# A change to a kernel

A Trainium2 kernel in Tile. Each change is traced through the code before it is run; then its result is given, and at the end why.

## The inputs

From the reference program:

~~~python
D_MODEL = 1024
BATCH = 1
SEQ = 512
DEPTH = 4
N_MIXERS = 3
D_FF = 4 * D_MODEL
Q_BLOCK = 128
ROPE_BASE = 10000.0
EPS = 1e-6
NEG_INF = -1e30
MLA_HEADS = 8
MLA_Q_RANK = 256
MLA_KV_RANK = 128
MLA_NOPE = 128
MLA_ROPE = 64
MLA_V = 128
SB_HEADS = 16
SB_HEAD_DIM = D_MODEL // SB_HEADS
RET_HEADS = 4
RET_KEY_DIM = D_MODEL // RET_HEADS
RET_VAL_DIM = 2 * D_MODEL // RET_HEADS
RET_CHUNK = 128
N_MLA_LAYERS = (DEPTH + 2) // 3
N_SB_LAYERS = (DEPTH + 1) // 3
N_RET_LAYERS = DEPTH // 3
DEPTH_2 = 1
HEAD_DIM = 64
ROPE_DIMS = HEAD_DIM // 4
ROPE_THETA = 500000.0
NORM_EPS = 1e-6
NEG_INF_2 = -1e30
NSA_HEADS = 8
NSA_KV_GROUPS = 2
NSA_Q_PER_KV = NSA_HEADS // NSA_KV_GROUPS
CMP_BLOCK = 32
CMP_STRIDE = 16
CMP_HIDDEN = 256
SLC_BLOCK = 64
SLC_TOPN = 16
FORCE_SCORE = 1e3
WIN = 512
NSA_QBLOCK = 64
DIL_PATTERNS = ((128, 1), (512, 4), (2048, 16))
DIL_GROUPS = len(DIL_PATTERNS)
DIL_HEADS_PER_GROUP = 4
DIL_WIDTH = DIL_HEADS_PER_GROUP * HEAD_DIM
DIL_BLOCK = 128
def setup_inputs(seed=0):
    out = dict(first_inputs(seed))
    for name, value in second_inputs(seed + 1).items():
        if name != "x":
            out[name + "_2"] = value
    return out
def setup_inputs(seed=0):
    import zlib
    import numpy as np
    out = dict(_drawn_inputs(seed))
    spreads = {}
    factors = {'mla_q_norm': 4.087,
     'ret_gn_g': 2.841,
     'norm1_g_2': 5.163,
     'nsa_q_norm_2': 8.0,
     'nsa_k_norm_2': 8.0,
     'cmp_pe_k_2': 8.0,
     'cmp_pe_v_2': 7.553,
     'dil_q_norm_2': 8.0,
     'dil_k_norm_2': 8.0,
     'norm2_g_2': 13.544}
    for name, (base, spread) in spreads.items():
        noise = np.random.default_rng([zlib.crc32(name.encode()), seed]).standard_normal(out[name].shape)
        drawn = base * np.exp(spread * noise) if base else spread * noise
        out[name] = __import__('jax').numpy.asarray(drawn.astype(out[name].dtype))
    for name, factor in factors.items():
        out[name] = (out[name] * factor).astype(out[name].dtype)
    return out
~~~

## The kernel

This version passes the check below. Parts that the changes do not touch are left out, as marked.

~~~python
import math
import numpy as np
import concourse.bass as bass
import concourse.tile as tile
from concourse import mybir
F32 = mybir.dt.float32
F32R = mybir.dt.float32r
BF = mybir.dt.bfloat16
I32 = mybir.dt.int32
U32 = mybir.dt.uint32
AF = mybir.ActivationFunctionType
OP = mybir.AluOpType
AX = mybir.AxisListType
PSUM = bass.MemoryType.PSUM
# ... lines 15 to 20 stand in the diff
TWO_PI_2 = float(np.frombuffer(np.uint32(np.float32(2 * math.pi - 6.28125).view(np.uint32) & 0xFFFFF000).tobytes(), np.float32)[0])
TWO_PI_3 = 2 * math.pi - TWO_PI_1 - TWO_PI_2
MAGIC = 12582912.0
def f32(t):
    return t.bitcast(F32)
def weave(*lists):
    items = []
    for li, l in enumerate(lists):
        for k, f in enumerate(l):
            items.append(((k + 0.5) / len(l), li, k, f))
    for it in sorted(items, key=lambda z: z[:3]):
        it[3]()
# ... lines 33 to 40 left out
class Net:
    def __init__(self, tc, a, out, upto=99):
# ... lines 43 to 45 left out
        self.sct = ["hnat"]
    def mm3(self, out, l, r, start, stop):
        mm = self.nc.tensor.matmul
# ... lines 49 to 54 stand in the diff
            nc.scalar.activation(hi, src, AF.Copy)
        else:
            nc.vector.tensor_copy(hi, src)
        if lo_eng == "dve":
            nc.vector.tensor_sub(lo, src, f32(hi))
        else:
            nc.gpsimd.tensor_sub(lo, src, f32(hi))
# ... lines 62 to 64 left out
            return self.g.tile([128, 1024], F32, tag="mod", bufs=4, name="ug")
        if self.wide and self.sn % 10 in (2, 5, 8):
            return self.g.tile([128, 1024], F32, tag="y", bufs=4, name="uy")
        return self.g.tile([128, 1024], F32, tag="wst", bufs=3, name="wst")
    def wload(self, src, k, n, lo_eng="pool", x=None):
        nc = self.nc
        st = self.stage()
        nc.sync.dma_start(st[:, : k * n], src)
        if x is None:
            self.wn += 1
            x = self.wn % (3 + self.wxn) >= 3
        pool, bufs = (self.wx, self.wxn) if x and self.wxn else (self.g, 3)
        th, tl = ("whi", "wlo") if pool is self.g or self.wtag is None else (self.wtag, self.wtag)
        hi = pool.tile([128, 1024], F32R, tag=th, bufs=bufs if th != tl else 3, name="whi")
        lo = pool.tile([128, 1024], F32R, tag=tl, bufs=bufs if th != tl else 3, name="wlo")
        self.split(hi[:, : k * n], lo[:, : k * n], st[:, : k * n], "act", lo_eng)
        v = lambda t: t[:, : k * n].rearrange("p (k n) -> p k n", k=k)
        return v(hi), v(lo)
    def rstd(self, parts, n, d):
        e = self.nc.vector
        sm = self.g.tile([128, 4, 8], F32, tag="rs", bufs=4, name="rs")
# ... lines 86 to 92 left out
        for _ in range(3):
# ... lines 94 to 100 left out
    def small(self, shape, tag, bufs=4, dt=F32):
        return self.g.tile(shape, dt, tag=tag, bufs=bufs, name=tag)
    def sumsq(self, src, acc, n=1024):
# ... lines 104 to 106 left out
        return self.pp.tile([128, 512], F32, tag="ps", bufs=2, name="ps")
    def tp(self):
        return self.pp.tile([128, 512], F32, tag="tp", bufs=2, name="tp")
    def row_bank(self):
        self.rn += 1
        return self.ps() if self.rn % 2 else self.tp()
    def acc(self):
        return self.pp.tile([128, 512], F32, tag="acc", bufs=4, name="acc")
    def transpose_into(self, src_blocks, hi, lo, bank=None):
        nc = self.nc
        p = self.acc() if bank is None else bank
        n = len(src_blocks)
        for j, s in enumerate(src_blocks):
            nc.tensor.transpose(p[:, j * 128 : (j + 1) * 128], s, self.ident)
        pv = p[:, : n * 128]
        if len(hi.shape) == 3:
            pv = pv.rearrange("p (n c) -> p n c", n=n)
        self.split(hi, lo, pv)
    def setup(self):
        nc, g, a = self.nc, self.g, self.a
        ident = g.tile([128, 128], F32, tag="ident", bufs=1, name="ident")
        nc.sync.dma_start(ident, a["ident"])
        self.ident = ident
        self.identb = g.tile([128, 128], BF, tag="identb", bufs=1, name="identb")
# ... lines 131 to 133 left out
        c = g.tile([128, 1024], F32, tag="hnat", bufs=2, name="c")[:, :8]
# ... lines 135 to 147 left out
        m = g.tile([128, 1024], F32, tag="hnat", bufs=2, name="mtmp")[:, :256].rearrange("p (m c) -> p m c", m=2)
# ... lines 149 to 153 left out
        cs = self.g.tile([128, 1024], F32, tag="mod", bufs=4, name="cs")
        cos, sin = cs[:, :512], cs[:, 512:]
        ia = self.g.tile([128, 1024], F32, tag="hnat", bufs=2, name="ia")
        kr = self.g.tile([128, 1024], F32, tag="hnat", bufs=2, name="kr")
# ... lines 158 to 162 left out
        for t, off, add in ((cos, 0.25, math.pi / 2), (sin, 0.0, 0.0)):
# ... lines 164 to 174 left out
    def ada(self, i, m, first=None):
# ... lines 176 to 179 left out
            row = pool.tile([1, 2, 1024], F32, tag="row", bufs=2, name="row")
# ... lines 181 to 191 left out
            out = g.tile([128, 1024], F32, tag="mod", bufs=4, name="mod")
# ... lines 193 to 201 left out
        acc = g.tile([128, 1024], F32, tag="adacc", bufs=1, name="adacc")
        for k in range(8):
            st = g.tile([128, 1024], F32, tag="wst", bufs=3, name="wst")
# ... lines 205 to 209 left out
        b = g.tile([128, 1024], F32, tag="hnat", bufs=2, name="adb")
        nc.sync.dma_start(b, a["ada_b"][i, m : m + 1, :].to_broadcast([128, 1024]))
        out = g.tile([128, 1024], F32, tag="mod", bufs=4, name="mod")
        gi = {1: 0, 2: 1, 4: 2, 5: 3}.get(m)
        if gi is not None:
            ng = g.tile([128, 1024], F32, tag="ng", bufs=1, name="ng")
# ... lines 216 to 222 left out
        elif m in (2, 5):
# ... lines 224 to 234 left out
            h = self.g.tile([128, 1024], F32, tag="hnat", bufs=2, name="hnat")
# ... lines 236 to 240 left out
        sl = slice(t * 128, t * 128 + 128)
# ... lines 242 to 255 left out
    def mm_nat(self, lhs, unit, nk, evac, tail=8, lo_eng="pool", unit_k=2):
# ... lines 257 to 287 left out
                gl = p.tile([128, 512], F32R, tag="gl", bufs=8, name="gl")
# ... lines 289 to 312 left out
            def mm2(c):
                def lhs(k, t):
                    gh, gl = gs[c * FT + k]
                    sl = slice(t * 128, t * 128 + 128)
                    return gh[:, sl], gl[:, sl]
                def unit(half, u):
                    return a["w2"][i, half, c * (FT // 2) + u]
                def evac(t, half, ps):
                    sl = slice(half * 512, half * 512 + 512)
                    if c == 0:
                        nc.scalar.activation(y[t][:, sl], ps, AF.Copy)
                    else:
                        nc.vector.tensor_add(y[t][:, sl], ps, y[t][:, sl])
                    if c == NCH - 1:
                        self.sumsq(y[t][:, sl], ss[t][:, half : half + 1], 512)
                        nc.gpsimd.tensor_mul(y[t][:, sl], y[t][:, sl], G[0][:, sl])
                        if half == 1:
                            self.post_norm(t, y[t], ss[t])
                            nxt(t)
                self.mm_nat(lhs, unit, FT, evac, tail=8 if c == NCH - 1 else 2)
# ... lines 333 to 341 left out
        uv = self.g.tile([128, 1024], F32, tag="hnat", bufs=2, name="uv")
# ... lines 343 to 347 left out
    def pair(self, pool, tag, bufs, shape=(128, 512)):
        return (pool.tile(list(shape), F32R, tag=tag + "h", bufs=bufs, name=tag + "h"),
                pool.tile(list(shape), F32R, tag=tag + "l", bufs=bufs, name=tag + "l"))
    def mla(self, j, hT, done, mid, cs, ws):
        nc, a, tc = self.nc, self.a, self.tc
        scale = 192.0 ** -0.5
        with tc.tile_pool(name="mla%d" % j, bufs=1) as p:
            self.wx, self.wxn = p, 2
            cos, sin = cs
            gn = self.g.tile([128, 1024], F32, tag="ng", bufs=1, name="gn")
# ... lines 358 to 372 left out
                ln = self.g.tile([128, 1024], F32, tag="hnat", bufs=2, name="ln")
# ... lines 374 to 408 left out
            W, Q, KK, PE_, PR, PS = {}, {}, {}, {}, {}, {}
            def load(hf):
                W[hf] = (self.wload(a["mla_qn"][j, hf], 2, 512), self.wload(a["mla_qp"][j, hf], 4, 256))
            def proj(h):
# ... lines 413 to 425 left out
                def pe_():
                    pq = []
                    w = W[h // 4][1]
                    for s in range(2):
                        ps = self.acc()
                        c0 = (h // 2 % 2) * 128
                        for k in range(2):
                            self.mm3(ps, (w[0][:, 2 * s + k, c0 : c0 + 128], w[1][:, 2 * s + k, c0 : c0 + 128]), (lat[0][:, k], lat[1][:, k]), k == 0, k == 1)
                        pq.append(ps)
                    PR[h // 2] = self.rope_pair(p, pq[0], pq[1], cos, sin)
# ... lines 436 to 453 stand in the diff
            def out(h):
                c0 = (h % 4) * 128
                v = V[h // 4]
                return self.attend(p, PS[h], lambda jj: (v[jj][:, 0, c0 : c0 + 128], v[jj][:, 1, c0 : c0 + 128]), oT[0][:, h], oT[1][:, h])
# ... lines 458 to 481 left out
    def sb(self, j, hT, done, mid):
        nc, a, tc, g = self.nc, self.a, self.tc, self.g
        scale = 64.0 ** -0.5
        with tc.tile_pool(name="sb", bufs=1) as po:
            oTf = po.tile([128, 8, 512], F32, tag="oTf", bufs=1, name="oTf")
            with tc.tile_pool(name="sbi", bufs=1) as p:
                self.wx, self.wxn = p, 1
                one = p.tile([128, 512], BF, tag="one", bufs=1, name="one")
# ... lines 490 to 496 stand in the diff
                        sl = slice(t * 128, t * 128 + 128)
# ... lines 498 to 504 stand in the diff
                    st = {}
# ... lines 506 to 514 left out
                def rows(h):
                    pr = h // 2
                    rs = slice(h % 2 * 64, h % 2 * 64 + 64)
# ... lines 518 to 528 stand in the diff
                        q = p.tile([128, 514], F32, tag="q", bufs=2, name="q")
                        nc.scalar.activation(f[:, :n], ps[:, :n], AF.Sigmoid, scale=-scale)
                        nc.scalar.activation(e, ps[:, :n], AF.Sigmoid, scale=scale)
                        nc.gpsimd.memset(q[:, n : n + 1], 1.0)
                        nc.vector.tensor_tensor_scan(q[:, 0:n][:, ::-1], f[:, :n][:, ::-1], one[:, :n], 1.0, op0=OP.mult, op1=OP.mult)
                        (nc.vector if t % 2 else nc.gpsimd).tensor_mul(e, e, q[:, 1 : n + 1])
# ... lines 535 to 545 stand in the diff
                    if s >= 3:
                        L.append(out(s - 3))
                    if 2 <= s <= 17:
                        L.append(rows(s - 2))
# ... lines 550 to 559 left out
        oT = [self.new_hT()]
# ... lines 561 to 570 left out
    def ret(self, j, hT, done, mid):
        nc, a, tc, g = self.nc, self.a, self.tc, self.g
        with tc.tile_pool(name="ret", bufs=1) as po:
            oTf = po.tile([128, 16, 512], F32, tag="oTf", bufs=1, name="oTf")
            cos, sin = self.rope_tables(1, False)
            with tc.tile_pool(name="reti", bufs=1) as p:
                GD, QK, V, SD, SG = {}, {}, {}, {}, {}
                def consts(h):
                    gd = g.tile([128, 1024], F32, tag="ng", bufs=1, name="gd")
# ... lines 580 to 591 left out
                        u = g.tile([128, 1024], F32, tag="hnat", bufs=2, name="u")
                        v = g.tile([128, 1024], F32, tag="hnat", bufs=2, name="v")
# ... lines 594 to 640 left out
                        sf = g.tile([128, 1024], F32, tag="hnat", bufs=2, name="sf")
# ... lines 642 to 674 left out
            with tc.tile_pool(name="reto", bufs=1) as p2:
                self.out_proj(oTf, 16, lambda half, u: a["ret_out"][j, half, u], done, p2)
    def softmax_row(self, p, ps, t, scale, gate=None):
        n = 128 * (t + 1)
        e = p.tile([128, n], F32, tag="P%d" % t, bufs=2, name="P")
        self.gated_row(e, ps[:, :n], scale, gate)
        return e
    def gated_row(self, e, ps, scale, gate):
        nc = self.nc
        sm = self.small([128, 4], "sm", 6)
        nc.vector.reduce_max(sm[:, 0:1], ps, axis=AX.X)
# ... lines 686 to 721 stand in the diff
    def bcast(self, src, n, tag="mod", bufs=4):
        t = self.g.tile([128, 1024], F32, tag=tag, bufs=bufs, name="bc")
        self.nc.sync.dma_start(t[:, :n], src.to_broadcast([128, n]))
        return t[:, :n]
    def scratch(self):
        self.nn += 1
        if self.nn % 2:
            tag = self.sct[self.nn // 2 % len(self.sct)]
            self.sc = self.g.tile([128, 2, 512], F32, tag=tag, bufs=2 if tag == "hnat" else 1, name="nr")
        return self.sc[:, 1 - self.nn % 2]
    def norm_rope(self, ps, n, gain, cs, np_=128):
# ... lines 733 to 736 left out
        sq, nat = w[:np_, 256 : 256 + n], w[:np_, :n]
# ... lines 738 to 748 left out
        bc = lambda s, d: s[:, None, :].to_broadcast([np_, nh, d])
# ... lines 750 to 755 left out
        steps, later, W = [], [], {}
# ... lines 757 to 772 left out
    def natural(self, lhs, units, ku, n, use):
        st = {}
        def unit(u):
            if u == 0:
                st["pv"] = [self.acc() for _ in range(4)]
            w = self.wload(units[u], ku, n)
            for kk in range(ku):
                k = u * ku + kk
                for t in range(4):
                    self.mm3(st["pv"][t][:, :n], lhs(k, t), (w[0][:, kk], w[1][:, kk]), k == 0, k == 7)
            if u == 8 // ku - 1:
                for t in range(4):
                    use(t, st["pv"][t][:, :n])
        return [lambda u=u: unit(u) for u in range(8 // ku)]
    def compress(self, pout, z, hT, cs, res):
# ... lines 788 to 810 stand in the diff
            Xs, ph = st["Xs"], st["ph"]
            w = self.wload(a["cmp_w1"][z, u], 4, 256)
            for kk in range(4):
                q = 4 * u + kk
                self.mm3(ph[:62, :256], (Xs[0][:, q], Xs[1][:, q]), (w[0][:, kk], w[1][:, kk]), q == 0, q == 15)
            if u == 3:
                st["hid"] = hid = st["c"][:62, 256:512]
                nc.scalar.activation(hid, ph[:62, :256], AF.Gelu_apprx_tanh)
# ... lines 819 to 824 left out
        def second():
            hs = st["hs"]
            w2 = self.wload(a["cmp_w2"][z], 2, 64)
            po = self.ps()
            for g_ in range(2):
# ... lines 830 to 843 stand in the diff
            for d in range(2):
                nc.vector.tensor_copy(dup[:31, :, d], nat.rearrange("p (g d) -> p g d", g=2))
            st["dup"] = dup
# ... lines 847 to 858 stand in the diff
        lhs = lambda k, t: (hT[0][:, k, t * 128 : t * 128 + 128], hT[1][:, k, t * 128 : t * 128 + 128])
        with tc.tile_pool(name="nsk", bufs=1) as pk:
# ... lines 861 to 870 stand in the diff
                gq, gk = gqk[:, :512], gqk[:, 512:]
                qT = self.pair(p, "qT", 1, (128, 4, 512))
                kT = self.pair(p, "kT", 1, (128, 4, 512))
                def use_q(pp):
                    def use(t, ps):
# ... lines 876 to 882 stand in the diff
                    dup = g.tile([128, 1024], F32, tag="mod", bufs=4, name="dup")
                    dv = dup[:, :512].rearrange("p (x d e) -> p x d e", x=4, d=2)
                    for d in range(2):
                        nc.scalar.activation(dv[:, :, d], nat.rearrange("p (x e) -> p x e", x=4), AF.Copy)
# ... lines 887 to 889 left out
                c0, c1 = (self.compress(pk, z, hT, rp[:31, 4], kv) for z in range(2))
                st = self.by_token(lhs, [(a["nsa_k"], use_k), (a["nsa_q"][0], use_q(0)), (a["nsa_q"][1], use_q(1))], 2)
                for f in st[:4]:
                    f()
# ... lines 894 to 905 stand in the diff
                gc = gates[:, 0].rearrange("p (h b) -> p h b", b=3)[:, :, 0]
                nc.vector.tensor_scalar(gc, gc, rm[:, 0:1], None, op0=OP.mult)
                PS, PO = {}, {}
# ... lines 909 to 930 stand in the diff
                    rs = slice(h % 2 * 64, h % 2 * 64 + 64)
# ... lines 932 to 949 stand in the diff
                    if s >= 1:
                        h, br = divmod(s - 1, 2)
                        if br == 0:
                            PO[h] = []
                            L.append([lambda: None, uses[h]])
                        L.append(out(h, br))
                    if s < 16:
                        h, br = divmod(s, 2)
# ... lines 958 to 964 left out
    def dil(self, hT, oT, fill):
        nc, a, tc, g = self.nc, self.a, self.tc, self.g
        scale = 0.125
        lhs = lambda k, b: (hT[0][:, k, b : 512 : 4], hT[1][:, k, b : 512 : 4])
        with tc.tile_pool(name="dil", bufs=1) as p:
# ... lines 970 to 972 left out
            m = self.g.tile([128, 1024], F32, tag="hnat", bufs=2, name="m")
# ... lines 974 to 980 left out
            for pr in range(2):
                T = self.pair(p, "t", 1, (128, 6, 512))
                qT, kT = [z[:, 0:3] for z in T], [z[:, 3:6] for z in T]
                def use_qk(x):
                    def use(b, ps):
                        nat = self.norm_rope(ps, 256, gn[:, x * 256 : x * 256 + 256], rp[:, b])
                        sl = slice(b * 128, b * 128 + 128)
                        bl = slice(2 * x, 2 * x + 2)
                        return lambda: self.transpose_into([nat[:, y * 128 : y * 128 + 128] for y in range(2)], T[0][:, bl, sl], T[1][:, bl, sl], self.tp())
                    return use
                steps = self.by_token(lhs, [(a["dil_qk"][pr, x], use_qk(x)) for x in range(3)], 3)
# ... lines 992 to 999 stand in the diff
                    PS[hh] = [None] * 4
                    def row(b):
                        sl = slice(b * 128, b * 128 + 128)
                        q = lambda x: (qT[0][rs, x, sl], qT[1][rs, x, sl])
# ... lines 1004 to 1012 left out
                        sm = p.tile([128, 8], F32, tag="smd", bufs=4, name="smd")
                        nc.vector.reduce_max(sm[:, 0:1], ps, axis=AX.X)
                        nc.vector.reduce_max(sm[:, 1:2], p2[:, :256], axis=AX.X)
                        nc.vector.tensor_scalar(sm[:, 3:4], sm[:, 0:1], sm[:, 1:2], -scale, op0=OP.max, op1=OP.mult)
                        e0 = p.tile([128, 512], F32, tag="P0", bufs=6, name="P0")
                        e1 = p.tile([128, 256], F32, tag="P1", bufs=6, name="P1")
                        nc.scalar.activation(e0, ps, AF.Exp, bias=sm[:, 3:4], scale=scale, accum_out=sm[:, 4:5])
# ... lines 1020 to 1031 stand in the diff
                            st["po"] = self.acc()
                        pt = self.pair(p, "pt", 2)
# ... lines 1034 to 1040 stand in the diff
                        st["pt", x + 3] = pt
                    def far2(x):
# ... lines 1043 to 1051 stand in the diff
                weave(out(0), rows(1))
                tail = [out(1)]
            weave(*tail, fill)
            self.sct = ["hnat"]
    def block2(self, hT):
        nc, a, tc, g = self.nc, self.a, self.tc, self.g
        lhs = lambda k, t: (hT[0][:, k, t * 128 : t * 128 + 128], hT[1][:, k, t * 128 : t * 128 + 128])
        with tc.tile_pool(name="b2", bufs=1) as pb, tc.tile_pool(name="b2d", bufs=1, space=bass.MemoryType.DRAM) as pd:
            Md = pd.tile([16, 128, 512], F32, tag="Md", bufs=1, name="Md")
# ... lines 1061 to 1067 stand in the diff
                nc.scalar.activation(s_, ps, AF.Copy)
                nc.sync.dma_start(Md[j], s_)
            fill = [lambda j=j: gate(j) for j in range(16)]
# ... lines 1071 to 1078 left out
            with tc.tile_pool(name="mg", bufs=1) as p:
# ... lines 1080 to 1112 left out
    def peer(self, hn, hT):
        nc, a, tc, g = self.nc, self.a, self.tc, self.g
        X, NT, N = 64, 128, 384
        self.wide = True
        with tc.tile_pool(name="peer", bufs=1) as p, tc.tile_pool(name="peerd", bufs=1, space=bass.MemoryType.DRAM) as pd:
# ... lines 1118 to 1131 left out
            Q = {}
# ... lines 1133 to 1137 left out
                q = g.tile([128, 2, 512], F32R, tag="hnat", bufs=2, name="q")
# ... lines 1139 to 1179 left out
                    eq = g.tile(B4, F32, tag="ng" if f else "adacc", bufs=1, name="eq")
# ... lines 1181 to 1208 left out
                oh = g.tile([128, 2, 4, 128], F32, tag="hnat", bufs=2, name="oh")
# ... lines 1210 to 1227 left out
            def hidden(i):
                for j in range(i, min(i + 3, NT)):
                    if j not in W:
                        W[j] = self.wload(a["peer_uT"][j], 8, 128)
                w = W[i]
                ps = self.tp()
                for k in range(8):
                    self.mm3(ps[:, :N], (w[0][:, k], w[1][:, k]), (hT[0][:, k, 128:], hT[1][:, k, 128:]), k == 0, k == 7)
                H = p.tile([128, N], F32, tag="H", bufs=4, name="H")
                nc.scalar.activation(H, ps[:, :N], AF.Gelu_apprx_tanh)
                if i < X:
                    nc.sync.dma_start(Hd[i], H)
                else:
                    HS[i] = H
# ... lines 1242 to 1339 left out
    def run(self):
        nc, tc, a = self.nc, self.tc, self.a
        with tc.tile_pool(name="g", bufs=1) as g, tc.tile_pool(name="pp", bufs=1, space=PSUM) as pp:
# ... lines 1343 to 1345 left out
            with tc.tile_pool(name="start", bufs=1) as p:
# ... lines 1347 to 1412 left out
def _units(w, ku, nb):
    K, N = w.shape
    return np.ascontiguousarray(
        w.reshape(K // (128 * ku), ku, 128, N // nb, nb).transpose(3, 0, 2, 1, 4)
    ).reshape(N // nb, K // (128 * ku), 128, ku * nb)
def _halves_swapped(w, d):
    K, N = w.shape
    return w.reshape(K, N // d, 2, d // 2)[:, :, ::-1].reshape(K, N)
def second_layout(n, o):
    w = n["w_in_2"]
    row = lambda v: np.ascontiguousarray(v).reshape(1, -1)
# ... lines 1424 to 1442 stand in the diff
    o["cmp_pe"], o["cmp_w1"], o["cmp_w2"] = np.stack(pe), np.stack(w1), np.stack(w2)
    d = dl.reshape(1024, 3, 3, 2, 128).transpose(3, 2, 0, 1, 4)
    d = d.reshape(2, 3, 1024, 384)
    o["dil_qk"] = np.stack([_units(np.concatenate([d[pr, 0], d[pr, 1]], axis=1), 4, 256) for pr in range(2)])
# ... lines 1447 to 1489 left out
        pe.append(np.stack([_units(np.concatenate([z, z], 1), 8, 128)[0, 0] for z in (kp, ks)]))
# ... lines 1491 to 1535 left out
~~~

## The check

Each version is built for the chip and then run in the instruction-level simulator with its race detector on. The run must end, and the outputs must be finite and agree with the reference within bounds. A version can fail by a data race, a semaphore race, a deadlock, NaN or inf, wrong values, a read of memory that it has not written, or a refusal by the build. The simulator fills memory that was never written with NaN and refuses most reads of bytes that still belong to an earlier tile. Tile gives a tile its slot at its first write; tiles of one tag take their slots in the order in which the code first writes them, while other ready work may be reordered; a deadlock over slots is found when the kernel is built.

## Change 1, to the kernel above

~~~diff
--- before.py
+++ after.py
@@ -15,6 +15,8 @@
 D = 1024
 S = 512
 EPS = 1e-6
+ACTN = 128
+ACTG = 384
 NEG = -1e30
 TWO_PI_1 = 6.28125
 TWO_PI_2 = float(np.float32(2 * math.pi - 6.28125))
@@ -49,6 +51,12 @@
         mm(out, l[0], r[0], start=start, stop=False)
         mm(out, l[0], r[1], start=False, stop=False)
         mm(out, l[1], r[0], start=False, stop=stop)
+    def mm2(self, out, l, r, start, stop):
+        self.nc.tensor.matmul(out, l, r[0], start=start, stop=False)
+        self.nc.tensor.matmul(out, l, r[1], start=False, stop=stop)
+    def join(self, dst, ps):
+        self.nc.scalar.activation(dst, ps[64:128], AF.Copy)
+        self.nc.vector.tensor_add(dst, ps[0:64], dst)
     def split(self, hi, lo, src, hi_eng="act", lo_eng="dve"):
         nc = self.nc
         if hi_eng == "act":
@@ -436,18 +444,20 @@
                 return [k_, q_] + ([pe_] if h % 2 == 0 else [])
             def pe_split(h):
                 PE_[h // 2] = self.pair(p, "qpe", 1)
-                self.split(PE_[h // 2][0], PE_[h // 2][1], PR[h // 2])
+                for e, d in enumerate(PE_[h // 2]):
+                    r, o = slice(e * 64, e * 64 + 64), slice(64 - e * 64, 128 - e * 64)
+                    self.split(d[r], d[o], PR[h // 2][r])
             def rows(h):
                 rs = slice(h % 2 * 64, h % 2 * 64 + 64)
                 PS[h] = [None] * 4
                 def row(t):
                     n = 128 * (t + 1)
-                    m = max(n, 256)
                     sl = slice(t * 128, n)
                     qq, kk, qpe = Q[h], KK[h], PE_[h // 2]
                     ps = self.row_bank()
-                    self.mm3(ps[:, :m], (qq[0][:, sl], qq[1][:, sl]), (kk[0][:, :m], kk[1][:, :m]), True, False)
-                    self.mm3(ps[:, :m], (qpe[0][rs, sl], qpe[1][rs, sl]), (kpe[0][rs, :m], kpe[1][rs, :m]), False, False)
+                    self.mm3(ps[:, :n], (qq[0][:, sl], qq[1][:, sl]), (kk[0][:, :n], kk[1][:, :n]), True, False)
+                    nc.tensor.matmul(ps[:, :n], qpe[h % 2][:, sl], kpe[0][:, :n], start=False, stop=False)
+                    nc.tensor.matmul(ps[:, :n], qpe[h % 2][rs, sl], kpe[1][rs, :n], start=False, stop=False)
                     nc.tensor.matmul(ps[:, sl], self.identb, self.masks[:, 0], start=False, stop=True)
                     PS[h][t] = self.softmax_row(p, ps, t, scale)
                 return [lambda t=t: row(t) for t in range(4)]
@@ -490,7 +500,7 @@
                 nc.vector.memset(one, 1.0)
                 V, QK, PS = {}, {}, {}
                 def make_v(gr):
-                    V[gr] = [g.tile([128, 2, 2, 256], F32R, tag="y", bufs=4, name="v") for _ in range(2)]
+                    V[gr] = [g.tile([128, 2, 4, 2, 64], F32R, tag="y", bufs=4, name="v") for _ in range(2)]
                     ws = [self.wload(a["sb_v"][j, gr, u], 4, 256) for u in range(2)]
                     def tok(t):
                         ps = self.acc()
@@ -498,7 +508,8 @@
                         for k in range(8):
                             w = ws[k // 4]
                             self.mm3(ps[:, :256], (hT[0][:, k, sl], hT[1][:, k, sl]), (w[0][:, k % 4], w[1][:, k % 4]), k == 0, k == 7)
-                        self.split(V[gr][t // 2][:, t % 2, 0], V[gr][t // 2][:, t % 2, 1], ps[:, :256])
+                        v = V[gr][t // 2][:, t % 2]
+                        self.split(v[:, :, 0], v[:, :, 1], ps[:, :256].rearrange("p (h d) -> p h d", d=64))
                     return [lambda t=t: tok(t) for t in range(4)]
                 def proj(pr, s):
                     w = self.wload(a["sb_qk"][j, s, pr], 8, 128)
@@ -518,11 +529,10 @@
                     PS[h] = [None] * 4
                     def row(t):
                         n = 128 * (t + 1)
-                        m = max(n, 256)
                         sl = slice(t * 128, n)
                         q, k = QK[pr, 0], QK[pr, 1]
                         ps = self.row_bank()
-                        self.mm3(ps[:, :m], (q[0][rs, sl], q[1][rs, sl]), (k[0][rs, :m], k[1][rs, :m]), True, False)
+                        self.mm3(ps[:, :n], (q[0][rs, sl], q[1][rs, sl]), (k[0][rs, :n], k[1][rs, :n]), True, False)
                         nc.tensor.matmul(ps[:, sl], self.identb, self.masks[:, 1], start=False, stop=True)
                         e = p.tile([128, n], F32, tag="P%d" % t, bufs=2, name="P")
                         f = p.tile([128, 512], F32, tag="f", bufs=2, name="f")
@@ -535,11 +545,9 @@
                         PS[h][t] = e
                     return [lambda t=t: row(t) for t in range(4)]
                 def out(h):
-                    c0 = (h // 2 % 2) * 128
                     rs = slice(h % 2 * 64, h % 2 * 64 + 64)
                     v = V[h // 4]
-                    return self.attend(p, PS[h], lambda jj: (v[jj // 2][:, jj % 2, 0, c0 : c0 + 128], v[jj // 2][:, jj % 2, 1, c0 : c0 + 128]),
-                                       oTf[rs, h // 2], None, rs)
+                    return self.attend(p, PS[h], lambda jj: v[jj // 2][:, jj % 2, h % 4].rearrange("p e d -> p (e d)"), oTf[rs, h // 2], None)
                 weave(make_v(0))
                 for s in range(19):
                     L = []
@@ -686,36 +694,38 @@
         nc.vector.tensor_scalar(sm[:, 1:2], sm[:, 0:1], -scale, None, op0=OP.mult)
         nc.scalar.activation(e, ps, AF.Exp, bias=sm[:, 1:2], scale=scale, accum_out=sm[:, 2:3])
         nc.vector.reciprocal(sm[:, 3:4], sm[:, 2:3])
+        act = e.shape[1] >= (ACTN if gate is None else ACTG)
         if gate is None:
-            nc.gpsimd.tensor_scalar(e, e, sm[:, 3:4], None, op0=OP.mult)
+            if act:
+                nc.scalar.activation(e, e, AF.Copy, scale=sm[:, 3:4])
+            else:
+                nc.gpsimd.tensor_scalar(e, e, sm[:, 3:4], None, op0=OP.mult)
+        elif act:
+            nc.vector.tensor_scalar(sm[:, 3:4], sm[:, 3:4], gate, None, op0=OP.mult)
+            nc.scalar.activation(e, e, AF.Copy, scale=sm[:, 3:4])
         else:
             nc.gpsimd.tensor_scalar(e, e, sm[:, 3:4], gate, op0=OP.mult, op1=OP.mult)
-    def attend(self, p, P, V, ohi, olo, rows=slice(0, 128), po=None, first=True, last=True):
+    def attend(self, p, P, V, ohi, olo, po=None, first=True, last=True):
         nc = self.nc
         st = {"po": [] if po is None else po}
         pts = [None] * 4
         def tr(jj):
             n = 512 - 128 * jj
-            if jj == 3:
-                pt = self.pair(p, "pz", 1, (128, 256))
-                for z in pt:
-                    nc.gpsimd.memset(f32(z[:, :128]), 0.0)
-                d = [z[:, 128:] for z in pt]
-            else:
-                pt = self.pair(p, "pt", 2)
-                pt = d = [z[:, :n] for z in pt]
-            self.transpose_into([P[t][:, jj * 128 : (jj + 1) * 128] for t in range(jj, 4)], d[0], d[1])
-            pts[jj] = pt
+            pts[jj] = [z[:, :n] for z in self.pair(p, "pt", 2)]
+            self.transpose_into([P[t][:, jj * 128 : (jj + 1) * 128] for t in range(jj, 4)], *pts[jj])
         def pv(jj):
             if not st["po"]:
                 st["po"].append(self.acc())
-            o = st["po"][0]
-            self.mm3(o[:, min(jj, 2) * 128 :], V(jj), pts[jj], first and jj == 0, last and jj == 3)
+            o = st["po"][0][:, jj * 128 :]
+            if olo is None:
+                self.mm2(o, V(jj), pts[jj], first and jj == 0, last and jj == 3)
+            else:
+                self.mm3(o, V(jj), pts[jj], first and jj == 0, last and jj == 3)
         def fin():
             if last:
-                o = st["po"][0][rows]
+                o = st["po"][0]
                 if olo is None:
-                    nc.scalar.activation(ohi, o, AF.Copy)
+                    self.join(ohi, o)
                 else:
                     self.split(ohi, olo, o)
         return [lambda: tr(0), lambda: tr(1), lambda: (pv(0), tr(2)), lambda: (pv(1), tr(3)), lambda: pv(2), lambda: (pv(3), fin())]
@@ -788,23 +798,23 @@
         nc, a, g = self.nc, self.a, self.g
         st = {}
         fl = lambda t: t.rearrange("p b n -> p (b n)")
-        def grouped(g_):
-            if g_ == 0:
-                st["c"] = c = g.tile([128, 1024], F32, tag=("adacc", "ng")[z], bufs=1, name="c")
-                nc.sync.dma_start(c[:, :16], a["cmp_pe"][z])
-                st["X"] = g.tile([128, 1024], F32, tag="mod", bufs=4, name="X")[:, :992].rearrange("p (q g n) -> p q g n", q=16, g=2)
-            w = self.wload(a["z_cmp"][z, g_], 8, 128)
+        def grouped():
+            st["c"] = c = g.tile([128, 1024], F32, tag=("adacc", "ng")[z], bufs=1, name="c")
+            nc.sync.dma_start(c[:, :32], a["cmp_pe"][z])
+            X = g.tile([128, 1024], F32, tag="mod", bufs=4, name="X")[:, :992].rearrange("p (q g n) -> p q g n", q=16, g=2)
+            w = self.wload(a["z_cmp"][z], 8, 128)
             ps = self.ps()
             for k in range(8):
                 self.mm3(ps, (w[0][:, k], w[1][:, k]), (hT[0][:, k], hT[1][:, k]), k == 0, k == 7)
             v = ps.rearrange("p (n q) -> p q n", q=16)
-            for hf in range(2):
-                r = slice(hf * 64, hf * 64 + 64)
-                nc.vector.tensor_tensor(st["X"][r, :, g_, :], v[r, :, hf : hf + 31], st["c"][r, :16, None].to_broadcast([64, 16, 31]), op=OP.add)
-            if g_ == 1:
-                Xs = [g.tile([128, 1024], F32R, tag="y", bufs=4, name="Xs")[:, :992] for _ in range(2)]
-                self.split(Xs[0], Xs[1], st["X"].rearrange("p q g n -> p (q g n)"))
-                st["Xs"] = [x.rearrange("p (q n) -> p q n", q=16) for x in Xs]
+            for g_ in range(2):
+                s = slice(g_ * 64, g_ * 64 + 64)
+                for hf in range(2):
+                    pe = c[s, hf * 16 : hf * 16 + 16, None].to_broadcast([64, 16, 31])
+                    nc.vector.tensor_tensor(X[hf * 64 : hf * 64 + 64, :, g_], v[s, :, hf : hf + 31], pe, op=OP.add)
+            Xs = [g.tile([128, 1024], F32R, tag="y", bufs=4, name="Xs")[:, :992] for _ in range(2)]
+            self.split(Xs[0], Xs[1], X.rearrange("p q g n -> p (q g n)"))
+            st["Xs"] = [x.rearrange("p (q n) -> p q n", q=16) for x in Xs]
         def hidden(u):
             if u == 0:
                 st["ph"] = self.ps()
@@ -830,14 +840,13 @@
                 for b in range(2):
                     s = slice(g_ * 31, g_ * 31 + 31)
                     self.mm3(po[:31, g_ * 64 : g_ * 64 + 64], (hs[0][:, b, s], hs[1][:, b, s]), (w2[0][:, b], w2[1][:, b]), b == 0, b == 1)
+            if z == 1:
+                res[1] = out = pout.tile([32, 2, 2, 64], F32R, tag="vc", bufs=1, name="vc")
+                nc.vector.memset(f32(out), 0.0)
+                self.split(out[:31, :, 0], out[:31, :, 1], po[:31, :128].rearrange("p (g d) -> p g d", g=2))
+                return
             dup = st["c"][:32, 512:768].rearrange("p (g d e) -> p g d e", g=2, d=2)
             nc.vector.memset(dup, 0.0)
-            if z == 1:
-                for d in range(2):
-                    nc.scalar.activation(dup[:31, :, d], po[:31, :128].rearrange("p (g d) -> p g d", g=2), AF.Copy)
-                res[1] = out = self.pair(pout, "vc", 1, (32, 2, 128))
-                self.split(out[0], out[1], dup.rearrange("p g d e -> p g (d e)"))
-                return
             gain = st["c"][:31, 768:896]
             nc.sync.dma_start(gain, a["kc_gain"].to_broadcast([31, 128]))
             nat = self.norm_rope(po[:31, :128], 128, gain, cs, 31)
@@ -847,12 +856,14 @@
         def last():
             if z == 1:
                 return
-            res[0] = out = self.pair(pout, "kc", 1, (128, 2, 32))
+            res[0] = out = self.pair(pout, "kc", 1, (128, 128))
+            for z_ in out:
+                nc.gpsimd.memset(f32(z_), 0.0)
             pt = self.ps()
             for g_ in range(2):
                 nc.tensor.transpose(pt[:, g_ * 32 : g_ * 32 + 32], st["dup"][:, g_].rearrange("p d e -> p (d e)"), self.ident[:32, :32])
-            self.split(fl(out[0]), fl(out[1]), pt[:, :64])
-        return [lambda: grouped(0), lambda: grouped(1)], [lambda u=u: hidden(u) for u in range(4)] + [turn, second, last]
+            self.split(out[0][:, :64], out[1][:, :64], pt[:, :64])
+        return [grouped], [lambda u=u: hidden(u) for u in range(4)] + [turn, second, last]
     def nsa(self, hT, oT, fill, pb):
         nc, a, tc, g = self.nc, self.a, self.tc, self.g
         scale = 0.125
@@ -861,10 +872,8 @@
             rp = pk.tile([128, 5, 32], F32, tag="rp", bufs=1, name="rp")
             nc.sync.dma_start(rp, a["rope2"][0:5].rearrange("t p c -> p t c"))
             with tc.tile_pool(name="nsa", bufs=1) as p:
-                cm = self.scratch()[:, :128].rearrange("p (t c) -> p t c", t=4)
+                cm = p.tile([128, 4, 32], F32, tag="cm", bufs=1, name="cm")
                 nc.sync.dma_start(cm, a["cmask"].rearrange("t p c -> p t c"))
-                cmb = p.tile([128, 4, 32], BF, tag="cmb", bufs=1, name="cmb")
-                nc.vector.tensor_copy(cmb, cm)
                 rm = p.tile([128, 1], F32, tag="rm", bufs=1, name="rm")
                 nc.sync.dma_start(rm, a["rowmask"])
                 gqk = self.bcast(a["qk_gain"], 768)
@@ -876,7 +885,15 @@
                         nat = self.norm_rope(ps, 256, gq[:, pp * 256 : pp * 256 + 256], rp[:, t])
                         sl = slice(t * 128, t * 128 + 128)
                         bl = slice(2 * pp, 2 * pp + 2)
-                        return lambda: self.transpose_into([nat[:, b * 128 : b * 128 + 128] for b in range(2)], qT[0][:, bl, sl], qT[1][:, bl, sl], self.tp())
+                        def later():
+                            pt = self.tp()
+                            for b in range(2):
+                                nc.tensor.transpose(pt[:, b * 128 : b * 128 + 128], nat[:, b * 128 : b * 128 + 128], self.ident)
+                            v = pt[:, :256].rearrange("p (b c) -> p b c", b=2)
+                            for e, d in enumerate(qT):
+                                r, o = slice(e * 64, e * 64 + 64), slice(64 - e * 64, 128 - e * 64)
+                                self.split(d[r, bl, sl], d[o, bl, sl], v[r])
+                        return later
                     return use
                 def use_k(t, ps):
                     nat = self.norm_rope(ps, 256, gk, rp[:, t])
@@ -894,12 +911,13 @@
                 weave(st[4:], c0[0] + c1[0], [fill.pop(0)])
                 V = [None] * 4
                 def use_v(t, ps):
-                    V[t] = vt = g.tile([128, 2, 512], F32R, tag="y", bufs=4, name="v")
-                    self.split(vt[:, 0], vt[:, 1], ps)
+                    if t % 2 == 0:
+                        V[t // 2] = g.tile([128, 2, 4, 2, 64], F32R, tag="y", bufs=4, name="v")
+                    v = V[t // 2][:, t % 2]
+                    self.split(v[:, :, 0], v[:, :, 1], ps[:, :256].rearrange("p (x d) -> p x d", d=64))
+                    nc.scalar.activation(gates[:, t], ps[:, 256:], AF.Sigmoid)
                 gates = p.tile([128, 4, 24], F32, tag="gates", bufs=1, name="gates")
-                gl = self.natural(lhs, a["nsa_g"], 8, 24, lambda t, ps: nc.scalar.activation(gates[:, t], ps, AF.Sigmoid))
-                weave(c0[1], c1[1], [fill.pop(0), fill.pop(0)] + gl)
-                weave(self.natural(lhs, a["nsa_v"], 2, 512, use_v), [fill.pop(0)])
+                weave(c0[1], c1[1], self.natural(lhs, a["nsa_v"], 2, 280, use_v), [fill.pop(0) for _ in range(3)])
                 kc, vc = kv[0], kv[1]
                 self.wx, self.wxn, self.wtag = None, 0, None
                 oT += [pb.tile([128, 2, 512], F32, tag="ob", bufs=3, name="oT") for _ in range(3)]
@@ -909,22 +927,35 @@
                 def small(h):
                     pr, g_ = h // 2, h // 4
                     rs = slice(h % 2 * 64, h % 2 * 64 + 64)
-                    Pc = []
+                    st = {}
+                    bc = lambda z: z[:, :, None].to_broadcast([128, 4, 32])
                     def row(t):
-                        ps = self.row_bank()
-                        sl = slice(t * 128, t * 128 + 128)
-                        self.mm3(ps[:, :32], (qT[0][rs, pr, sl], qT[1][rs, pr, sl]), (kc[0][rs, g_], kc[1][rs, g_]), True, False)
-                        nc.tensor.matmul(ps[:, :32], self.identb, cmb[:, t], start=False, stop=True)
-                        e = p.tile([128, 32], F32, tag="Pc", bufs=8, name="Pc")
-                        self.gated_row(e, ps[:, :32], scale, gates[:, t, 3 * h : 3 * h + 1])
-                        Pc.append(e)
+                        if t == 0:
+                            st["ps"] = self.row_bank()
+                        o = st["ps"][:, t * 128 : t * 128 + 128]
+                        q = qT[h % 2][:, pr, t * 128 : t * 128 + 128]
+                        nc.tensor.matmul(o, q, kc[0], start=True, stop=False)
+                        nc.tensor.matmul(o, q[rs], kc[1][rs], start=False, stop=True)
+                        if t == 3:
+                            v = st["ps"].rearrange("p (t x) -> p t x", t=4)[:, :, g_ * 32 : g_ * 32 + 32]
+                            st["e"] = e = p.tile([128, 4, 32], F32, tag="Pc", bufs=2, name="Pc")
+                            sm = self.small([128, 8], "sm", 6)
+                            m, r = sm[:, 0:4], sm[:, 4:8]
+                            nc.vector.tensor_tensor(e, v, cm, op=OP.add)
+                            nc.vector.reduce_max(m, e, axis=AX.X)
+                            nc.vector.tensor_tensor(e, e, bc(m), op=OP.subtract)
+                            nc.scalar.activation(e, e, AF.Exp, scale=scale)
+                            nc.vector.reduce_sum(r, e, axis=AX.X)
+                            nc.vector.reciprocal(r, r)
+                            nc.vector.tensor_tensor(r, r, gates[:, :, 3 * h], op=OP.mult)
+                            nc.vector.tensor_tensor(e, e, bc(r), op=OP.mult)
                     def use():
                         pt = self.acc()
                         for t in range(4):
-                            nc.tensor.transpose(pt[:32, t * 128 : t * 128 + 128], Pc[t], self.ident)
+                            nc.tensor.transpose(pt[:32, t * 128 : t * 128 + 128], st["e"][:, t], self.ident)
                         pct = tuple(z[:32] for z in self.pair(p, "pt", 2))
                         self.split(pct[0], pct[1], pt[:32])
-                        self.mm3(PO[h][0], (vc[0][:, g_], vc[1][:, g_]), pct, False, False)
+                        self.mm2(PO[h][0], vc[:, g_].rearrange("p e d -> p (e d)"), pct, False, False)
                     return [lambda t=t: row(t) for t in range(4)], use
                 def rows(h, br):
                     pr, kx = h // 2, 2 * br + h // 4
@@ -932,18 +963,19 @@
                     PS[h, br] = [None] * 4
                     def row(t):
                         n = 128 * (t + 1)
-                        m = max(n, 256)
                         sl = slice(t * 128, n)
                         ps = self.row_bank()
-                        self.mm3(ps[:, :m], (qT[0][rs, pr, sl], qT[1][rs, pr, sl]), (kT[0][rs, kx, :m], kT[1][rs, kx, :m]), True, False)
+                        q = qT[h % 2][:, pr, sl]
+                        nc.tensor.matmul(ps[:, :n], q, kT[0][:, kx, :n], start=True, stop=False)
+                        nc.tensor.matmul(ps[:, :n], q[rs], kT[1][rs, kx, :n], start=False, stop=False)
                         nc.tensor.matmul(ps[:, sl], self.identb, self.masks[:, 0], start=False, stop=True)
                         PS[h, br][t] = self.softmax_row(p, ps, t, scale, gates[:, t, 3 * h + 1 + br : 3 * h + 2 + br])
                     return [lambda t=t: row(t) for t in range(4)]
                 def out(h, br):
-                    c0 = (2 * br + h // 4) * 128
+                    x = 2 * br + h // 4
                     rs = slice(h % 2 * 64, h % 2 * 64 + 64)
-                    return self.attend(p, PS[h, br], lambda jj: (V[jj][:, 0, c0 : c0 + 128], V[jj][:, 1, c0 : c0 + 128]),
-                                       oT[h // 4][rs, h // 2 % 2], None, rs, PO[h], br == 0, br == 1)
+                    return self.attend(p, PS[h, br], lambda jj: V[jj // 2][:, jj % 2, x].rearrange("p e d -> p (e d)"),
+                                       oT[h // 4][rs, h // 2 % 2], None, PO[h], br == 0, br == 1)
                 uses = {}
                 for s in range(17):
                     L = []
@@ -992,8 +1024,8 @@
                 weave(steps, *tail, take(1))
                 V = [None] * 4
                 def use_v(b, ps):
-                    V[b] = vt = g.tile([128, 2, 512], F32R, tag="y", bufs=4, name="v")
-                    self.split(vt[:, 0, :384], vt[:, 1, :384], ps)
+                    V[b] = vt = g.tile([128, 8, 2, 64], F32R, tag="y", bufs=4, name="v")
+                    self.split(vt[:, :6, 0], vt[:, :6, 1], ps.rearrange("p (x d) -> p x d", d=64))
                 PS = {}
                 def rows(hh):
                     rs = slice(hh * 64, hh * 64 + 64)
@@ -1020,12 +1052,13 @@
                         nc.scalar.activation(e1, p2[:, :256], AF.Exp, bias=sm[:, 3:4], scale=scale, accum_out=sm[:, 5:6])
                         nc.vector.tensor_add(sm[:, 6:7], sm[:, 4:5], sm[:, 5:6])
                         nc.vector.reciprocal(sm[:, 7:8], sm[:, 6:7])
-                        nc.gpsimd.tensor_scalar(e0, e0, sm[:, 7:8], None, op0=OP.mult)
+                        nc.scalar.activation(e0, e0, AF.Copy, scale=sm[:, 7:8])
                         nc.gpsimd.tensor_scalar(e1, e1, sm[:, 7:8], None, op0=OP.mult)
                         PS[hh][b] = (e0, e1)
                     return [lambda b=b: row(b) for b in range(4)]
                 def out(hh, pr=pr, V=V, PS=PS):
                     rs = slice(hh * 64, hh * 64 + 64)
+                    v = lambda b, x: V[b][:, 2 * x + hh].rearrange("p e d -> p (e d)")
                     st = {}
                     def near(c):
                         if c == 0:
@@ -1034,7 +1067,7 @@
                         self.transpose_into([PS[hh][b][0][:, c * 128 : c * 128 + 128] for b in range(4)], pt[0], pt[1])
                         st["pt", c] = pt
                     def near2(c):
-                        self.mm3(st["po"], (V[c][:, 0, 0:128], V[c][:, 1, 0:128]), st["pt", c], c == 0, False)
+                        self.mm2(st["po"], v(c, 0), st["pt", c], c == 0, False)
                     def far(x):
                         pt = self.pair(p, "pt", 2)
                         self.transpose_into([PS[hh][b][1][:, x * 128 - 128 : x * 128] for b in range(4)], pt[0], pt[1])
@@ -1043,9 +1076,9 @@
                         pt = st["pt", x + 3]
                         for b in range(4):
                             sl = slice(b * 128, b * 128 + 128)
-                            self.mm3(st["po"][:, sl], (V[b][:, 0, x * 128 : x * 128 + 128], V[b][:, 1, x * 128 : x * 128 + 128]), (pt[0][:, sl], pt[1][:, sl]), False, x == 2 and b == 3)
+                            self.mm2(st["po"][:, sl], v(b, x), (pt[0][:, sl], pt[1][:, sl]), False, x == 2 and b == 3)
                         if x == 2:
-                            nc.scalar.activation(oT[2][rs, pr].rearrange("p (i b) -> p b i", b=4), st["po"][rs].rearrange("p (b i) -> p b i", b=4), AF.Copy)
+                            self.join(oT[2][rs, pr].rearrange("p (i b) -> p b i", b=4), st["po"].rearrange("p (b i) -> p b i", b=4))
                     return [lambda: near(0), lambda: near(1), lambda: (near2(0), near(2)), lambda: (near2(1), near(3)), lambda: (near2(2), far(1)),
                             lambda: (near2(3), far(2)), lambda: far2(1), lambda: far2(2)]
                 weave(rows(0), self.natural(lhs, a["dil_v"][pr], 2, 384, use_v), take(1))
@@ -1061,7 +1094,7 @@
             oTf = []
             def gate(j):
                 w = self.wload(a["merge_g"][j], 8, 128)
-                ps = self.row_bank()
+                ps = self.row_bank() if j > 3 else self.tp()
                 for k in range(8):
                     self.mm3(ps, (w[0][:, k], w[1][:, k]), (hT[0][:, k], hT[1][:, k]), k == 0, k == 7)
                 s_ = pb.tile([128, 512], F32, tag="mgs", bufs=1, name="mgs")
@@ -1424,19 +1457,17 @@
     o["norm1_g"], o["norm2_g"] = row(n["norm1_g_2"]), row(n["norm2_g_2"])
     cuts = np.cumsum([0, 512] + [128] * 6 + [24, 2304, 2048])
     q, kc, vc, ks, vs, kw, vw, gt, dl, mg = (w[:, cuts[i] : cuts[i + 1]] for i in range(10))
-    dup = lambda z: np.concatenate([z, z], axis=1)
-    o["z_cmp"] = np.stack([np.stack([_units(dup(z[:, g * 64 : g * 64 + 64]), 8, 128)[0, 0] for g in range(2)]) for z in (kc, vc)])
+    o["z_cmp"] = np.stack([_units(z, 8, 128)[0, 0] for z in (kc, vc)])
     o["nsa_q"] = _units(q, 4, 256)
     o["nsa_k"] = _units(np.concatenate([ks, kw], 1), 4, 256)[0]
-    o["nsa_v"] = _units(np.concatenate([dup(z[:, g * 64 : g * 64 + 64]) for z in (vs, vw) for g in range(2)], 1), 2, 512)[0]
-    o["nsa_g"] = _units(gt, 8, 24)[0]
+    o["nsa_v"] = _units(np.concatenate([vs, vw, gt], 1), 2, 280)[0]
     kn = n["nsa_k_norm_2"]
     o["qk_gain"] = row(np.concatenate([np.tile(n["nsa_q_norm_2"], 8), kn[1], kn[1], kn[2], kn[2]]))
     o["kc_gain"] = row(np.tile(kn[0], 2))
     pe, w1, w2 = [], [], []
     for z in "kv":
         e = n["cmp_pe_%s_2" % z]
-        pe.append(np.concatenate([e[:16].T, e[16:].T], axis=0))
+        pe.append(np.tile(np.concatenate([e[:16].T, e[16:].T], axis=1), (2, 1)))
         v = n["cmp_w1_%s_2" % z].reshape(2, 4, 4, 64, 256)
         w1.append(v.transpose(1, 0, 3, 2, 4).reshape(4, 128, 1024))
         w2.append(_units(n["cmp_w2_%s_2" % z], 2, 64)[0, 0])
~~~

### Trace

1. Hunks in diff order.
- `ACTN = 128`, `ACTG = 384`.
- `mm2` (two matmuls); `join` (ScalarE copies `ps[64:128]` to `dst`, VectorE adds `ps[0:64]`).
- MLA `pe_split`: hi and lo stacked on partition halves of the `qpe` pair; `rows` drops `m = max(n, 256)`.
- SB: V becomes `[128,2,4,2,64]` on tag "y"; `rows` at width n; `out` uses the new `attend`.
- `gated_row`: normalisation moves to ScalarE Copy with a pointer scale for rows at least `ACTN` wide without a gate, `ACTG` wide with one; narrower rows stay on GpSimd.
- `attend`: tag "pz" and its memsets removed, four "pt" pairs, `mm2`/`join` when `olo is None`.
- `compress`: one `grouped`, 32 columns of `cmp_pe`, stacked `vc`, `kc` `(128,128)` zero filled.
- NSA: `cm` owns a tile; stacked `qT`; V and gates from one `natural` of width 280; `small` uses one bank for four rows.
- `dil`: stacked V, `mm2`, `join`.
- `gate`: `tp()` for j ≤ 3.
- Host layouts of `z_cmp`, `nsa_v`, `cmp_pe`.

2. Stacked q in MLA. e=0: `d[0:64]` = hi and `d[64:128]` = lo of `PR[0:64]`. e=1: hi at 64:128, lo at 0:64, from `PR[64:128]`. The first matmul contracts 128 rows, giving hi·kpe_hi + lo·kpe_hi, provided `kpe` is equal on both halves; the printed `np.concatenate([z, z], 1)` for `(kp, ks)` builds it so. The second takes `[rs]`, the hi rows, against `kpe[1][rs]`. The three products of `mm3` are all present. `tensor_sub(lo, src, f32(hi))` reads `PR[r]` and `d[r]` from the same start partition; only the output moves by 64. The Trainium skill, "VectorE: DVE Perf Modes", states that the compiler compares start partitions of the SBUF inputs, and these agree. `rope_pair` is left out.

3. `join`. SB h=0: `dst = oTf[0:64]`; ScalarE reads PSUM 64:128 into 0:64; the add reads `ps[0:64]` and `dst` at 0:64. For h=1 `dst` starts at 64 and `ps[0:64]` at 0: one PSUM input and one SBUF input, so no pair of SBUF inputs differs. With `v[...] "p e d -> p (e d)"`, output rows 0:64 hold Vhi·(Phi+Plo) and rows 64:128 hold Vlo·(Phi+Plo); the sum is the full product. Tile orders the two engines through `dst` and the bank.

4. Width n = 128 at t=0. `ps[:, :128]` is written with start=True, the mask lands on `sl = 0:128`, and `softmax_row` reads `ps[:, :n]`. Every column read is written. The output is below one bank and the column count is even.

5. `attend` slots. Tags "pth"/"ptl" have 2 bufs. Order: tr0 (slot 0), tr1 (slot 1), pv0, tr2, pv1, tr3, pv2, pv3. tr3 needs pt1 released, and pv1 precedes it in code. In NSA `use()` takes a further "pt" pair in a woven list `[lambda: None, uses[h]]`, position 0.75, which falls after out item 3 (0.583); out item 4 is also 0.75, and the tie goes to list index 0, `uses`. At that point pt2 and pt3 are both live, with readers pv2 and pv3 later in code. Does this deadlock? `pct`'s first write is the ScalarE split, which waits for pt2's release, that is pv2. pv2 needs pt2, V and `po`; on PSUM it accumulates into `PO[h][0]`, which `use()`'s `mm2(PO[h][0], ..., pct, ...)` writes earlier in code. So pv2 follows that `mm2` by the write-after-write on `po`.

6. The cycle, checked line by line. Positions for s odd-numbered such that br = 0 (s=1: h=0, br=0): L = [[None, use], out(0,0), rows...]. Out items sit at (k+0.5)/6 = 0.083, 0.25, 0.417, 0.583, 0.75, 0.917. `use` sits at 1.5/2 = 0.75 with li = 0; pv2 sits at 4.5/6 = 0.75 with li = 1. Both are exactly 0.75 in floating point. Code order: tr0, tr1, pv0, tr2, pv1, tr3, use, pv2, pv3.
 - First writes on "pth": pt0, pt1, pt2, pt3, pct. Two slots: pt2 takes pt0's, pt3 takes pt1's.
 - pct needs pt2 or pt3 released. pt2's reader is pv2 (`po[:, 256:]`), pt3's reader is pv3 (`po[:, 384:]`).
 - `use`'s `mm2` writes all 512 columns of `po` before them in code and reads pct.
 - pv2 and pv3 write overlapping bytes of `po`, so they depend on that `mm2`; the `mm2` depends on pct's write; pct's write needs a slot that only pv2 or pv3 frees.
 This is a closed cycle.

7. Why the passing code escaped it. There tr3 used `self.pair(p, "pz", 1, ...)`, so at `use` only pt2 was live on "pt" and pt1's slot was free after pv1. The removed block is what kept the count at two. Does the change move `pct` or raise bufs? `pct = tuple(z[:32] for z in self.pair(p, "pt", 2))` is unchanged and uses the same pool `p` that `out` hands to `attend`; the new line is `self.pair(p, "pt", 2)` for every jj. Tile tracks write-after-write in trace order, and the start=False accumulations into one tile are writes. Lines 958 to 964, which append `rows` and call the weave, are left out; the two lists in question and their order in L are printed, and further lists do not change their relative positions. Could reordering delay tr3's write so that pct goes first? Tiles of one tag are first written in code order, so pt3 takes its slot before pct. The cycle holds for h = 0 and for every head after.

8. `dil` out: near0, near1, near2(0), near2, near2(1), near3, near2(2), far1, near2(3), far2, far2(1), far2(2). Each new pair follows the reader of the pair two back, and `fill` takes no "pt". MLA and SB have one `attend` list per weave. No such cycle there.

9. PSUM "ps" tag (2 bufs). `weave(c0[1], c1[1], natural, fills)` holds two `ph` banks over four units; `gate(j)` for j ≤ 3 takes `tp()`, which keeps it off "ps". `natural` holds four "acc" banks from u=0 to u=3; `turn` is left out. Tag "y": two `Xs` pairs fill 4 slots; V tiles are first written at position 0.875, after the last `hidden` at 0.5.

10. `small`. Each t opens its group with start=True on its own 128 columns and closes it before the next t, so the cleared bits harm nothing and the data stays. `kc` columns 64:128 are memset before the read. `cm` is added before the max. `vc` row 31 is zero from the memset.

11. `grouped`. `v[s]` is PSUM, `pe` is the only SBUF input; `cmp_pe` is tiled to `[128,32]`, columns hf·16, matching `c[s, hf*16:...]`. `X` holds hf on partition halves as before. Width 280: `k*n = 560 ≤ 1024`; `ps[:, 256:]` is 24 gate columns, written before `gc` is scaled.

12. Weighing. The values trace correctly in the changed matmuls. The slot cycle of step 6 on tags "pth"/"ptl" in `nsa` stands on every schedule, since it rests on printed weave positions, tag order and the write order on `po`. It is found when the kernel is built, before any simulated fault. The forecast is a deadlock.

Verdict before the run: it deadlocks (chance of passing: 14 in 100).

### Result

The version deadlocked.

~~~text
DeadlockException: Deadlock detected!
Tile ug_28982 (needed by I-28983, InstDMACopy from kernel.py::80) is waiting for a slot of tag 'mod' of pool 'g' (bufs=4); all of that tag's slots are held by bc_25662, bc_28478, ug_28890, ug_28936.
Tile pth_23922 (needed by I-23924, InstActivation from kernel.py::63) is waiting for a slot of tag 'pth' (without tag= or offset=, a tile's tag is its name) of pool 'nsa' (bufs=2); all of that tag's slots are held by pth_23891, pth_23911.
Tile acc_23993 (needed by I-23994, InstMatmult from kernel.py::128) is waiting for a slot of tag 'acc' (without tag= or offset=, a tile's tag is its name) of pool 'pp' (bufs=4); all of that tag's slots are held by acc_23888, acc_23917, acc_23946, acc_23970.
Tile whi_24951 (needed by I-24953, InstActivation from kernel.py::63) is waiting for a slot of tag 'whi' (without tag= or offset=, a tile's tag is its name) of pool 'g' (bufs=3); all of that tag's slots are held by whi_24246, whi_24481, whi_24716.
Tile P_24075 (needed by I-24079, InstActivation from kernel.py::695) is waiting for a slot of tag 'P3' of pool 'nsa' (bufs=2); all of that tag's slots are held by P_23840, P_23936.
Tile P_24096 (needed by I-24100, InstActivation from kernel.py::695) is waiting for a slot of tag 'P2' of pool 'nsa' (bufs=2); all of that tag's slots are held by P_23861, P_23960.
Tile ps_24191 (needed by I-24192, InstMatmult from kernel.py::969) is waiting for a slot of tag 'ps' (without tag= or offset=, a tile's tag is its name) of pool 'pp' (bufs=2); all of that tag's slots are held by ps_24071, ps_24167.
Tile wst_25603 (needed by I-25604, InstDMACopy from kernel.py::80) is waiting for a slot of tag 'wst' (without tag= or offset=, a tile's tag is its name) of pool 'g' (bufs=3); all of that tag's slots are held by wst_24949, wst_25184, wst_25419.
[cut]
~~~

## Trying a fix

Step 6 found this cycle. pth_23922 is `pct`, first written by I-23924; pth_23891 and pth_23911 are the tiles of `tr(2)` and `tr(3)`, acc_23888 is `PO[0][0]` and acc_23917 the bank of `use`. The other printed waits likely follow; the message is cut.

~~~diff
--- before.py
+++ after.py
@@ -984,6 +984,7 @@
                         if br == 0:
                             PO[h] = []
+                        L.append(out(h, br))
+                        if br == 0:
                             L.append([lambda: None, uses[h]])
-                        L.append(out(h, br))
                     if s < 16:
                         h, br = divmod(s, 2)
~~~

The tie at 0.75 now falls to `out`, so `pv(2)` precedes `use` and frees the slot that `pct` takes; `pv(3)` follows on the other pair. `PO[h][0]` already exists and stays open until br = 1. No tile is added, so space is unchanged. The risks are a left-out line that depends on the order in `L`, and a later deadlock or value fault that this one hid. Chance of passing: 80 in 100.

The patched version passed the check.

The run confirms that the cycle is gone and that no other fault stopped the check; the patched version was not run on a chip. The swap cures the fault and gives up no part of the change: only the place of `use` among the matmuls moves. It still rests on the tie at 0.75, now broken the other way; a separate tag for `pct` would not. The caution about left-out lines that use `L` remains a guess.

## Why change 1 failed

The deciding rule comes from the check's description and the message: a tile waits at its first write for a slot of its tag, and those first writes keep the code's order, so the readers that free a slot must not depend on the waiting tile. Before the change, tag "pz" for `jj == 3` protected the unchanged `pct` line, leaving one "pt" slot free once `pv(1)` was done.

On a chip. The build stops while the instructions are being ordered, so no program exists and nothing reaches a chip.

The trace in hindsight. The forecast was right. Step 6 decided it, and step 7 named what had protected the earlier kernel.

Step 2 inferred equal `kpe` halves from one host line, with the code that builds `kpe` left out. Step 8's "one `attend` list per weave" rests on left-out lines for MLA, and step 9 left `turn` unseen. Step 7's "every head after" is by reading only. Step 10 did not test the bank that `small` holds across woven rows; the patched version keeps those four rows as separate items and passed.

The simulator pass of the patched version supports the value checks of steps 2 to 4, 10 and 11.

To carry over. When a change folds a separately tagged tile into a shared pool tag, write out the woven order of every user of that tag, ties included, and count live tiles against `bufs` at each first write. Then check whether the readers that would free a slot are ordered behind the waiting tile, here through a shared accumulator, but any other dependence closes the cycle as well.
